# A change to a kernel

A Trainium2 kernel in raw Bass. Each change is traced through the code before it is run; then its result is given, and at the end why.

## The inputs

From the reference program:

~~~python
D_MODEL = 2048
BATCH = 1
SEQ = 512
DEPTH = 1
GRID_W = 64
ROPE_THETA = 10000.0
Q_BLOCK = 128
RMS_EPS = 1e-6
MLA_HEADS = 8
MLA_Q_RANK = 512
MLA_KV_RANK = 256
MLA_NOPE_DIM = 128
MLA_ROPE_DIM = 64
MLA_V_DIM = 128
GQA_HEADS = 8
GQA_KV_HEADS = 2
GQA_HEAD_DIM = 128
GQA_GROUP = GQA_HEADS // GQA_KV_HEADS
N_EXPERTS = 16
EC_CAPACITY = 2
EXPERT_FF = 1024
IN_WIDTHS = (
    MLA_Q_RANK,
    MLA_KV_RANK,
    MLA_ROPE_DIM,
    GQA_HEADS * GQA_HEAD_DIM,
    GQA_KV_HEADS * GQA_HEAD_DIM,
    GQA_KV_HEADS * GQA_HEAD_DIM,
    D_MODEL,
    D_MODEL,
)
IN_COLS = sum(IN_WIDTHS)
IN_SPLITS = tuple(int(s) for s in np.cumsum(IN_WIDTHS)[:-1])
kernel_name = "hybrid_mla_gqa_axial_ec_moe_encoder"
_drawn_inputs = setup_inputs
def setup_inputs(seed: int = 0) -> dict:
    key = jax.random.key(seed)
    ks = jax.random.split(key, 24)
    f32 = jnp.float32
    L = DEPTH
    def w(k, shape, fan_in):
        return jax.random.normal(k, shape, f32) * (fan_in ** -0.5)
    def gain(k, shape):
        return 1.0 + 0.02 * jax.random.normal(k, shape, f32)
    return {
        "x": jax.random.normal(ks[0], (BATCH, SEQ, D_MODEL), f32),
        "c": jax.random.normal(ks[1], (BATCH, D_MODEL), f32),
        "w_ada": w(ks[2], (L, D_MODEL, 6 * D_MODEL), D_MODEL),
        "b_ada": 0.02 * jax.random.normal(ks[3], (L, 6 * D_MODEL), f32),
        "g_mix": gain(ks[4], (L, D_MODEL)),
        "w_in": w(ks[5], (L, D_MODEL, IN_COLS), D_MODEL),
        "g_cq": gain(ks[6], (L, MLA_Q_RANK)),
        "g_ckv": gain(ks[7], (L, MLA_KV_RANK)),
        "w_uq": w(ks[8], (L, MLA_Q_RANK, MLA_HEADS * (MLA_NOPE_DIM + MLA_ROPE_DIM)), MLA_Q_RANK),
        "w_ukv": w(ks[9], (L, MLA_KV_RANK, MLA_HEADS * (MLA_NOPE_DIM + MLA_V_DIM)), MLA_KV_RANK),
        "g_qn": gain(ks[10], (L, GQA_HEAD_DIM)),
        "g_kn": gain(ks[11], (L, GQA_HEAD_DIM)),
        "w_br_a": w(ks[12], (L, MLA_HEADS * MLA_V_DIM, D_MODEL), MLA_HEADS * MLA_V_DIM),
        "w_br_b": w(ks[13], (L, GQA_HEADS * GQA_HEAD_DIM, D_MODEL), GQA_HEADS * GQA_HEAD_DIM),
        "w_out": w(ks[14], (L, D_MODEL, D_MODEL), D_MODEL),
        "g_ffn": gain(ks[15], (L, D_MODEL)),
        "w_router": w(ks[16], (L, D_MODEL, N_EXPERTS), D_MODEL),
        "w_e_gate": w(ks[17], (L, N_EXPERTS, D_MODEL, EXPERT_FF), D_MODEL),
        "w_e_up": w(ks[18], (L, N_EXPERTS, D_MODEL, EXPERT_FF), D_MODEL),
        "w_e_down": w(ks[19], (L, N_EXPERTS, EXPERT_FF, D_MODEL), EXPERT_FF),
        "g_final": gain(ks[20], (D_MODEL,)),
    }
def setup_inputs(seed=0):
    import zlib
    import numpy as np
    out = dict(_drawn_inputs(seed))
    spreads = {}
    factors = {'g_mix': 6.085,
     'g_cq': 8.0,
     'g_ckv': 8.0,
     'g_qn': 8.0,
     'g_kn': 7.905,
     'g_ffn': 2.917,
     'g_final': 2.875}
    for name, (base, spread) in spreads.items():
        noise = np.random.default_rng([zlib.crc32(name.encode()), seed]).standard_normal(out[name].shape)
        drawn = base * np.exp(spread * noise) if base else spread * noise
        out[name] = __import__('jax').numpy.asarray(drawn.astype(out[name].dtype))
    for name, factor in factors.items():
        out[name] = (out[name] * factor).astype(out[name].dtype)
    return out
~~~

## The kernel

This version passes the check below. Parts that the changes do not touch are left out, as marked.

~~~python
import math
from contextlib import ExitStack
import numpy as np
import concourse.bass as bass
from concourse import mybir
P = 128
D = 2048
S = 512
T = S // P
KD = D // P
QR, KVR, ROPE, DH = 512, 256, 64, 128
HM, HG, KVG = 8, 8, 2
# ... lines 13 to 21 left out
ADA_W, NADA = 1024, 4
ADA_BLOCKS = 6 * D // ADA_W
ADA_FIRST = 4
# ... lines 25 to 29 left out
SC_USES = 20 // NADA + 2
# ... lines 31 to 41 left out
ROWS = 4
KG = KD // ROWS
DJ = ROWS // 2
STEPS = KD // 2
# ... lines 46 to 48 left out
SCALES = ((0, 2), (2, 2), (4, 4), (8, 4), (12, 4))
C_ID, C_FOLD, C_IOTA, C_QTAB = 0, 128, 192, 256
C_KC, C_KS, C_GC, C_GS, C_TRI, C_QSIN, C_END = 768, 896, 1024, 1280, 1536, 1664, 2176
def shape_constants():
# ... lines 53 to 65 left out
    k[:, C_TRI:C_QSIN] = np.triu(np.ones((P, P)))
# ... lines 67 to 75 left out
def encoder_block(nc, x, c, w_ada, b_ada, g_mix, w_in, g_cq, g_ckv, w_uq, w_ukv, g_qn, g_kn,
# ... lines 77 to 80 left out
    ds = bass.ds
# ... lines 82 to 90 left out
    w_router_v = w_router[0].rearrange("(k p j) n -> p k j n", p=P, j=ROWS)
    w_gate_v = w_e_gate[0].rearrange("e (k p j) n -> k p e (j n)", p=P, j=ROWS)
    w_up_v = w_e_up[0].rearrange("e (k p j) n -> k p e (j n)", p=P, j=ROWS)
# ... lines 94 to 97 left out
    with ctx:
        KB = 1024
# ... lines 100 to 108 left out
        def at(region, offset, name, shape, dt=F32):
            size = 4 * math.prod(shape[1:])
            assert offset + size <= sizes[region], (name, offset, size)
            return nc.alloc_sbuf_tensor_at(name, shape, dt, offset=base[region] + offset)
        stage = at("ring", 0, "stage", [P, NSTAGE, 2, W])
        w_hi = at("ring", 32 * KB, "w_hi", [P, NSPLIT, 2, W], F32R)
        w_lo = at("ring", 40 * KB, "w_lo", [P, NSPLIT, 2, W], F32R)
# ... lines 116 to 121 stand in the diff
        sh_tiles = [sh_tile[:, i, :] for i in range(4)] + [ada_tile[:, i, :] for i in range(NADA)]
        sh_acc = [at("B", (29 + 4 * i) * KB, f"sh_acc{i}", [P, ADA_W]) for i in range(2)]
        sc_rows = at("B", 0, "sc_rows", [P, W])
        wq = at("ada", 0, "wq", [P, 2, 4, 192])
        q_rot = at("ada", 6 * KB, "q_rot", [P, S])
# ... lines 127 to 143 left out
        first_scale = at("A", 0, "first_scale", [P, 8, ADA_W])
# ... lines 145 to 246 left out
        ones = small("ones", [P, P])
        modcol = small("modcol", [P, 96])
        bcol = small("bcol", [P, 96])
# ... lines 250 to 270 left out
        ffn_rows = at("B", 33 * KB, "ffn_rows", [3 * KG, P, ROWS])
        bank = [ctx.enter_context(nc.psum_tensor(f"bank{i}", [P, W], F32)) for i in range(8)]
# ... lines 273 to 280 left out
        ada_full = [sem(f"ada_full{i}") for i in range(NADA)]
        ada_done, ada_col_done, ada_col_ready = sem("ada_done"), sem("ada_col_done"), sem("ada_col_ready")
        act_seq, dve_seq = sem("act_seq"), sem("dve_seq")
# ... lines 284 to 288 left out
        sc_used, sc_rows_ready, sc_col_done, sh_done = sem("sc_used"), sem("sc_rows_ready"), sem("sc_col_done"), sem("sh_done")
# ... lines 290 to 322 left out
        def scale_slot(m):
# ... lines 324 to 329 left out
            return ada_tile[:, m % NADA, :], ada_full[m % NADA], 16 if m < 12 else 16 * ((m - 16) // NADA) + 32
# ... lines 331 to 345 left out
            return qg_hi[:, :], qg_lo[:, :], None
        def weights_split(H):
            return 6 * (H // 2) + 4 * (H % 2)
        def split_of(H, part):
            order = ("uqr", "uq", "uk", "uv") if H == 0 else ("uq", "uk", "uv", "uqr")
# ... lines 351 to 356 stand in the diff
        def wait_bank(eng, blk, b, n_end):
            if b < 3:
                eng.wait_ge(acc_done, 3 * blk + b + 1)
            else:
                eng.wait_ge(chunk_used, n_end + NSPLIT)
        @block.sync
        def _(sp):
# ... lines 364 to 367 left out
            def load_ada(m, k, r):
                sp.wait_ge(ada_done, m + 1)
                sp.dma_start(ada_tile[:, k % NADA, :], w_ada_v[:, k, ds(r * ADA_W, ADA_W)]).then_inc(ada_full[k % NADA], 16)
# ... lines 371 to 376 left out
            sp.dma_start(ffn_rows[0:KG, :, :], g_ffn[0].rearrange("(k p j) -> k p j", p=P, j=ROWS)).then_inc(rows_in, 16)
            sp.dma_start(ffn_rows[KG:3 * KG, :, :], b_ada[0, 3 * D:5 * D].rearrange("(k p j) -> k p j", p=P, j=ROWS)).then_inc(rows_in, 16)
            sc_count, sh_count = [0], [0]
            def load_scale(n):
                for _ in range(n):
                    m = sc_count[0]
                    sc_count[0] += 1
                    if m >= 20:
                        sp.wait_ge(sc_used, m - NADA + 1)
# ... lines 386 to 392 left out
                    sp.dma_start(tile.rearrange("p (k n) -> p k n", k=ks), w_ada_v[:, k:k + ks, col:col + ADA_W // ks]).then_inc(full, 16)
            def load_shift(n):
                for _ in range(n):
# ... lines 396 to 399 left out
                    if m >= KD + 8:
                        sp.wait_ge(sh_done, m - 7)
                    elif m >= KD + 4:
                        sp.wait_ge(sc_used, 32)
                    elif m >= 4:
                        sp.wait_ge(sh_done, m - 3)
                    i, full, _ = shift_slot(m)
                    sp.dma_start(sh_tiles[i], w_ada_v[:, m % KD, ADA_W * (m // KD):ADA_W * (m // KD + 1)]).then_inc(full, 16)
# ... lines 408 to 471 left out
            def load_ada_at(r, c8):
                for k in ADA_AT[c8]:
                    load_ada(KD * (r - ADA_FIRST) + k, k, r)
            sp.wait_ge(sh_done, 2 * KD)
            def load_gate(j, c8):
                load_chunk(N_GATE + 8 * j + c8, c8, w_in_v[:, 2 * c8:2 * c8 + 2, ds(LAT + GQ + W * j, W)])
            def load_branches(first, end):
                for c in range(first, end):
# ... lines 480 to 482 left out
            for c8 in range(8):
# ... lines 484 to 487 left out
                load_ada_at(ADA_FIRST, c8)
# ... lines 489 to 503 left out
            with sp.Fori(2, 7) as j:
# ... lines 505 to 514 left out
            def head_weights(b, H):
                sp.dma_start(wq[:, b, :, :], w_uq_v[:, :, ds(H * 192, 192)]).then_inc(hw_full[b], 16)
                sp.dma_start(wkv[:, b, :, :], w_ukv_v[:, :, ds(H * 256, 256)]).then_inc(hw_full[b], 16)
            sp.wait_ge(ada_done, NADA + KD * (ADA_BLOCKS - ADA_FIRST))
# ... lines 519 to 525 left out
            def load_gates(ab, j):
                sp.dma_start(sg_in[:, ab, :, :], sig_v[:, ds(KD * ab + 4 * j, 4), :]).then_inc(sg_full[ab], 16)
# ... lines 528 to 532 left out
            with sp.Fori(1, 4) as j:
                for c4 in range(4):
                    load_chunk(N_BR + 8 * j + c4, c4, w_bra_v[:, 2 * c4:2 * c4 + 2, ds(W * j, W)])
                sp.wait_ge(acc_free, G_BR + 8 * j)
                load_gates(0, j)
                for c4 in range(4):
                    load_chunk(N_BR + 8 * j + 4 + c4, 4 + c4, w_brb_v[:, 2 * c4:2 * c4 + 2, ds(W * j, W)])
# ... lines 540 to 543 left out
            sp.dma_start(w_rt[:, :, :].rearrange("p (k j) n -> p k j n", j=ROWS), w_router_v).then_inc(wr_in, 16)
# ... lines 545 to 548 left out
            with sp.Fori(1, 4) as j:
                for c8 in range(8):
                    load_chunk(N_OUT + 8 * j + c8, c8, w_out_v[:, 2 * c8:2 * c8 + 2, ds(W * j, W)])
            def load_first_chunk(c):
                stage_of, step, e = c // (2 * STEPS), c % (2 * STEPS) // 2, c % 2
                src = (w_gate_v, w_up_v, w_down_v)[stage_of][step // 2][:, e:e + 1, step % 2 * 4 * W:(step % 2 + 1) * 4 * W]
                slot = e_slot[expert_slot(0, c)]
                sp.dma_start(slot[:, :, :].rearrange("p j n -> p (j n)").unsqueeze(1), src).then_inc(expert_full(0, c)[0], 16)
            def load_wide_chunk(p, m):
                stage_of, g, e = m // (2 * KG), m % (2 * KG) // 2, m % 2
                src = (w_gate_v, w_up_v, w_down_v)[stage_of][g][:, ds(2 * p + e, 1), :]
# ... lines 560 to 566 left out
            def load_last_chunk(c):
                step, e = (c - 4 * STEPS) // 2, c % 2
                slot = e_slot[expert_slot(PAIRS - 1, c)]
                expert = 2 * (PAIRS - 1) + e
                if step < STEPS // 2:
                    rows = slice(step % 2 * 2, step % 2 * 2 + 2)
                    dst, src = slot[:, :, :], w_down_last_v[step // 2, expert, :, rows, 0:2 * W]
                else:
                    jd, u = 2 + (step - STEPS // 2) // 2, step % 2
# ... lines 576 to 600 left out
            with sp.Fori(2, PAIRS - 1) as p:
# ... lines 602 to 619 left out
        def _(pe):
            mm = nc.tensor.matmul
# ... lines 622 to 624 left out
            def row_columns():
# ... lines 626 to 628 left out
                for j in range(ROWS):
                    last = nc.tensor.transpose(bank[5][:, 160 + 3 * KG * j:160 + 3 * KG * (j + 1)], ffn_rows[:, :, j], ident[0:3 * KG, 0:3 * KG])
                last.then_inc(cols_done, 1)
            def ada_columns(i, done, count, ada_acc=ada_acc, by_rows=False):
                pe.wait_ge(done, count)
                pe.wait_ge(ada_col_ready, i + 1)
                for i in range(8):
                    at_col = (8 // ROWS * (i % ROWS) + i // ROWS if by_rows else i) * P
                    piece = (ada_cols if by_rows else ada_acc)[:, at_col:at_col + P]
                    last = mm(bank[7][:, i:i + 1], piece, ones[:, 0:1], start=True, stop=True)
# ... lines 639 to 646 stand in the diff
                        before(cc)
                    if ready is not None:
                        pe.wait_ge(ready_hi or ready, ready_from + 2 * cc + 2)
                    pe.wait_ge(hi_ready, n0 + cc + 1)
                    s = (k0 // 2 + cc) % NSPLIT
                    for b in range(4):
                        if beside is not None:
                            beside(cc, b)
                        if cc == 0:
                            pe.wait_ge(acc_free, (g0 if free_from is None else free_from) + b + 1)
                        passes = [(act_hi, w_hi), (act_lo, w_hi), (act_hi, w_lo)]
                        for i, (a, w) in enumerate(passes):
                            if b == 0 and i == 1 and ready_hi is not None:
# ... lines 660 to 662 left out
                            for kk in range(2):
                                first = cc == 0 and i == 0 and kk == 0
                                end = cc == (end_at or chunks) - 1 and i == 2 and kk == 1
                                k = 2 * cc + kk + k0
                                if weights_stationary:
                                    last = mm(bank[b][:, :], w[:, s, kk, b * P:(b + 1) * P], a[:, k, :], start=first, stop=end)
                                else:
                                    last = mm(bank[b][:, :], a[:, k, b * P:(b + 1) * P], w[:, s, kk, :], start=first, stop=end)
# ... lines 671 to 674 left out
            def scale_half(h, u):
# ... lines 676 to 679 left out
                for j in range(4):
                    last = mm(bank[6 + h][32 * j:32 * j + 32, 0:W // 2], sil32[:, 4 * u + j, :], tile[:, j * (W // 2):(j + 1) * (W // 2)],
                              start=u == 0, stop=u == 3)
                last.then_inc(sc_used, 1)
            def scale_unit(q, u):
                m = 8 * q + 2 * u
                for j in range(4):
# ... lines 687 to 689 left out
                    last = mm(bank[7][32 * j:32 * j + 32, :], sil32[:, 4 * u + j, :], tile[:, j % 2 * W:(j % 2 + 1) * W], start=u == 0, stop=u == 3)
                last.then_inc(sc_used, 2)
            def scale_columns(r):
                pe.wait_ge(sc_rows_ready, r + 1)
                for i in range(SCALES[r][1]):
                    last = mm(bank[7 if r else 6][:, i:i + 1], sc_rows[:, i * P:(i + 1) * P], ones[:, 0:1], start=True, stop=True)
                last.then_inc(sc_col_done, 1)
            def latent_chunk(n, between):
# ... lines 698 to 701 left out
                for b in range(4):
# ... lines 703 to 709 left out
                    for i, (a, w) in enumerate([(hT_hi, w_hi), (hT_lo, w_hi), (hT_hi, w_lo)]):
# ... lines 711 to 714 left out
                        for kk in range(2):
                            first = cc == 0 and i == 0 and kk == 0 and not (second and b != 2)
                            end = cc == 7 and i == 2 and kk == 1 and not (second and b < 2)
                            for acc, w0, w1 in parts:
                                last = mm(acc, a[:, 2 * cc + kk, b * P:(b + 1) * P], w[:, s, kk, w0:w1], start=first, stop=end)
# ... lines 720 to 744 left out
            for b in (4, 5):
                mm(bank[b][:, :], ident[:, :], zeros[:, :], start=True, stop=False)
# ... lines 747 to 773 left out
            def correction(cc):
# ... lines 775 to 779 left out
                for j in range(4):
                    last = mm(bank[4 + half][32 * j:32 * j + 32, 0:HALF], sh32[:, 4 * u + j, :], cor_tile[cc % NCOR][:, j, :],
                              start=u == 0, stop=u == 3)
                last.then_inc(cor_used, 1)
            def correction_rows(cc):
                if cc == 0:
                    pe.wait_ge(cor_rows_ready, 2)
                    for half, b in ((0, 6), (1, 4)):
                        mm(bank[b][:, 0:HALF], ones[:, :], cor_rows[:, half, :], start=True, stop=True).then_inc(cor_done, 1)
# ... lines 789 to 803 stand in the diff
                last.then_inc(pro_done, 1)
            def head_columns(h):
                return lambda t: zg[:, t, h * DH:(h + 1) * DH]
            def first_item(i):
                if i == 0:
                    pe.wait_ge(zpost_ready, 2)
# ... lines 810 to 813 left out
                elif i == 6:
                    transpose_item(i, 4, lambda t: kr2[:, t, :])
                else:
                    transpose_item(i, 4 + i % 2, head_columns(HG if i == KEYS0 else 0))
            def first_items(cc):
                first_item(cc)
# ... lines 820 to 826 stand in the diff
                return last
            def three(a_hi, a_lo, b_hi, b_lo):
                return [(a_hi, b_hi), (a_lo, b_hi), (a_hi, b_lo)]
            def by_k(n, pick):
                return [pick(k)[i] for i in range(3) for k in range(n)]
            def query_bank(i):
                return bank[4 + i % 2][:, :]
            def project(i):
# ... lines 835 to 847 left out
                else:
                    pe.wait_ge(ada_col_ready, ADA_BLOCKS - 1)
# ... lines 850 to 896 left out
            def times_v(a, kt):
# ... lines 898 to 904 left out
                mm(bank[4][:, :], v, pT[:, kt % 2, :], start=kt == 0, stop=kt == 3).then_inc(pv_done, 1)
# ... lines 906 to 937 left out
            def gate_row(q, diag):
                pe.wait_ge(diag_ready, q + 1)
                mm(bank[5][:, :], ones[:, :], diag[:, :, :], start=True, stop=True).then_inc(row_done, 1)
# ... lines 941 to 957 left out
            with pe.Fori(1, 4) as j:
                branch_blocks(j)
            def x1_channels(t, k):
                return x1[:, t, :].rearrange("q (k p j) -> q k p j", p=P, j=ROWS)[:, k // ROWS, :, k % ROWS]
# ... lines 962 to 1010 left out
            def gate_rows(tiles):
                for q in tiles:
                    pe.wait_ge(diag_ready, 5 + q)
                    mm(bank[q][:, :], ones[:, :], diag1[q][:, :, :], start=True, stop=True).then_inc(row_done, 1)
# ... lines 1015 to 1029 left out
            mm(bank[7][:, 64:64 + NE], shiftT[:, :], ident[0:NE, 0:NE], start=True, stop=True).then_inc(shift_done, 1)
# ... lines 1031 to 1167 left out
            def pe_pair(p, first, last_pair):
                if first:
                    for step in range(STEPS):
                        if step == 0:
                            pe.wait_ge(row_ready, 8)
                        pe.wait_ge(xg_ready, step + 1)
# ... lines 1174 to 1242 left out
            for t in range(T):
                pe.wait_ge(scat_added, 16 * (PAIRS - 1) + 8 + t + 1)
                mm(bank[4 + t][:, :], selT[:, t * P:(t + 1) * P].bitcast(F32), y32[3][:, :], start=True, stop=True).then_inc(scat_done, 1)
        @block.scalar
        def _(act):
            A = nc.scalar.activation
            def hi(n, c, width=W):
                act.wait_ge(stage_full[c % NSTAGE], 2 * (n - c % NSTAGE) + 16)
                act.wait_ge(chunk_used, n + 1)
                A(w_hi[:, c % NSPLIT, :, 0:width], stage[:, c % NSTAGE, :, 0:width], ACT.Copy).then_inc(hi_ready, 1)
            def load_table(function):
                A(unused[:, :], ones[:, 0:1], function)
# ... lines 1255 to 1260 left out
            def transposed_x(t):
                for i in range(1 if t < T - 1 else 2):
                    act.wait_ge(xT_done, 4 * t + i + 1)
                    A(xT[:, 4 * i:4 * i + 4, t * P:(t + 1) * P], bank[i][:, :].rearrange("p (k q) -> p k q", k=4), ACT.Copy).then_inc(xT_act, 1)
# ... lines 1265 to 1275 left out
            A(sc_rows[:, 0:W // 2], bank[6][:, 0:W // 2], ACT.Copy).then_inc(sc_rows_ready, 1)
            def scaled_hi(r):
# ... lines 1278 to 1281 left out
                for k in range(SCALES[r][0], sum(SCALES[r])):
                    A(hT_hi[:, k, :], xT[:, k, :], ACT.Copy, scale=a1[:, k:k + 1]).then_inc(hT_hi_ready, 1)
            def shifted_hi(k):
                act.wait_ge(ada_col_ready, 2 + k // 8)
                act.wait_ge(hT_lo_ready, k + 1)
                A(xT[:, k, :], xT[:, k, :], ACT.Identity, scale=a1[:, k:k + 1], bias=modcol[:, k:k + 1]).then_inc(h32_ready, 1)
                act.wait_ge(h32_ready, k + 1)
                act.wait_ge(chunk_used, N_Z + k // 2 * 2 + 2 + NSPLIT)
                A(hT_hi[:, k, :], xT[:, k, :], ACT.Copy).then_inc(hT_hi_ready, 1)
            def latent_hi(n):
                hi(N_Z + n, n, (QR, KVW)[n % 2])
            for r, (first, end) in enumerate(((0, 1), (1, 3), (3, 5), (5, 9), (9, 13))):
                for n in range(first, end):
# ... lines 1295 to 1300 left out
            for b in range(4):
                wait_bank(act, 0, b, N_Z + 15)
                A(zc[:, b, 0:QR], bank[b][:, :], ACT.Copy).then_inc(acc_free, 1)
            hi(N_Z + 16, 0)
            wait_bank(act, 1, 3, N_Z + 16)
            for b in range(3):
                A(zc[:, b, QR:LAT], bank[4 + b][:, 0:KVW], ACT.Copy).then_inc(acc_free, 1)
            A(zc[:, 3, QR:QR + W - KVW], bank[4][:, KVW:W], ACT.Copy)
            A(zc[:, 3, QR + W - KVW:LAT], bank[5][:, KVW:2 * KVW + KVW - W], ACT.Copy).then_inc(acc_free, 1)
# ... lines 1310 to 1312 left out
            def latent_squares(col, size, stat, first):
                for t in range(T):
                    act.wait_ge(act_seq, first + t)
# ... lines 1316 to 1322 left out
            for j in range(3):
# ... lines 1324 to 1336 left out
                for b in range(4):
                    wait_bank(act, 2 + j, b, N_Z + 24 + 8 * j)
                    A(zg[:, b, W * j:W * (j + 1)], bank[b][:, :], ACT.Copy).then_inc(acc_free, 1)
# ... lines 1340 to 1342 left out
            def latent_normalised(t):
                last = A(zc[:, t, QR:QR + KVR], zc[:, t, QR:QR + KVR], ACT.Copy, scale=zr[:, 13, t:t + 1])
                if t == T - 1:
                    last.then_inc(zpost_ready, 1)
            def item_hi(i):
# ... lines 1348 to 1350 left out
                if gain is None:
                    A(dst, src, ACT.Copy).then_inc(pro_hi, 1)
                else:
                    A(dst, src, ACT.Copy, scale=gain).then_inc(pro_hi, 1)
            def head_uq_hi(H):
# ... lines 1356 to 1360 left out
                A(uq_hi[:, :, :], wq[:, H % 2, :, 0:P], ACT.Copy).then_inc(hw_hi, 1)
            def head_uqr_hi(H):
# ... lines 1363 to 1368 left out
                A(uqr_hi[:, :, :, :].rearrange("p k e n -> p e k n"), wq[:, :, :, P:P + ROPE], ACT.Copy).then_inc(hw_hi, 1)
            def head_ukv_hi(H):
                if H == 0:
                    act.wait_ge(chunk_used, N_BR + 2)
                A(uk_hi[:, H % 2, :, :], wkv[:, H % 2, :, 0:P], ACT.Copy).then_inc(hw_hi, 1)
# ... lines 1374 to 1380 stand in the diff
                        if cc == 2:
                            item_hi(0)
                        item_hi(cc - 1)
                        if cc == 7:
                            item_hi(7)
                            item_hi(8)
                    if first and cc < 6:
                        head_squares(2, cc - 2)
                    if first and cc == 6:
                        act.wait_ge(act_seq, 4 + 8 + 48)
# ... lines 1391 to 1396 stand in the diff
                    A(sig[:, b, :], bank[b][:, :], ACT.Sigmoid).then_inc(acc_free, 1)
                    if b == 0 and not last_block:
                        hi(N_GATE + 8 + 8 * j, 0)
                    act.wait_ge(acc_free, G_GATE + 4 * j + b + 5)
# ... lines 1401 to 1413 stand in the diff
                    act.wait_ge(nmax_ready, 4 * a + qb + 1)
                    A(probs[b][:, qb, :], bank[qb][:, :], ACT.Exp, bias=nmax[:, b, 4 + qb:5 + qb], scale=zr[:, head, qb:qb + 1],
                      accum_out=rsum[:, b, qb:qb + 1]).then_inc(exp_done, 1)
            def normalise(a):
                b = a % 2
                act.wait_ge(rinv_seq, a + 1)
                for qb in range(4):
                    last = A(probs[b][:, qb, :], probs[b][:, qb, :], ACT.Copy, scale=rsum[:, b, 4 + qb:5 + qb])
                last.then_inc(p_ready, 1)
            def output_hi(a):
                k = a // 2 if a % 2 else HM + a // 2
                act.wait_ge(pv_done, 4 * a + 4)
                A(oT_hi[:, k, :], bank[4][:, :], ACT.Copy).then_inc(o_hi, 1)
            def head_inputs(i):
                pair = 1 - i % 2
                if pair:
                    act.wait_ge(proj_lo, rests(i) + 1)
                    A(qr_hi[:, :], q_rot[:, :], ACT.Copy).then_inc(proj_hi, 1)
                    act.wait_ge(proj_lo, rests(i) + 2)
                    A(qr2_hi[:, :], bank[5][:, :], ACT.Copy).then_inc(proj_hi, 1)
                act.wait_ge(proj_done, projected(i) + pair + 1)
                A(qn_hi[:, :], bank[4 + i % 2][:, :], ACT.Copy).then_inc(proj_hi, 1)
# ... lines 1436 to 1438 left out
                A(kn_hi[:, :], bank[7][:, :], ACT.Copy).then_inc(proj_hi, 1)
                if i % 2 == 0:
                    for half in range(2):
                        act.wait_ge(proj_done, projected(i) + 4 + half)
                        A(v_sb[:, 2 * half:2 * half + 2, :, :], bank[6 - half][:, :].rearrange("p (t e d) -> p t e d", t=2, e=2),
                          ACT.Copy).then_inc(proj_hi, 1)
# ... lines 1445 to 1479 left out
            def merged_hi(tiles, n):
                act.wait_ge(chunk_used, n + NSPLIT)
                for k in tiles:
                    act.wait_ge(mT_ready, k + 1)
                    A(mT_hi[:, k, :], mT[:, k, :], ACT.Copy).then_inc(m_hi, 1)
            for cc in range(3, 10):
                hi(N_BR + cc, cc % 8)
            with act.Fori(1, 3) as j:
# ... lines 1488 to 1500 left out
            def square_out(j, t):
# ... lines 1502 to 1504 left out
                A(junk3[:, :], x1[:, t, ds(W * j, W)], ACT.Square, accum_out=ssq2[:, t, ds(j, 1)]).then_inc(sq2_seq, 1)
# ... lines 1506 to 1509 left out
            with act.Fori(1, 3) as j:
# ... lines 1511 to 1515 left out
            for t in range(T):
                square_out(3, t)
                if t < 3:
                    act.wait_ge(h2T_done, 12 + t + 1)
                    act.wait_ge(logit_done, 3)
                    A(h2T[t][:, :], bank[4 + t % 2][:, :], ACT.Copy).then_inc(h2T_act, 1)
# ... lines 1522 to 1524 left out
            A(logits_sb[:, :], bank[6][:, :], ACT.Copy).then_inc(h2T_act, 1)
            def normalised(t):
                A(xn[:, t, :].rearrange("q (k j p) -> q k j p", j=ROWS, p=P), x1[:, t, :].rearrange("q (k p j) -> q k j p", p=P, j=ROWS),
                  ACT.Copy, scale=rstd[:, 12 + t:13 + t]).then_inc(xn2_ready, 1)
# ... lines 1529 to 1535 left out
            for q in range(4):
                act.wait_ge(row_done, 5 + q)
                A(gt_row[:, q * W:(q + 1) * W], bank[q][:, :], ACT.Copy).then_inc(row_ready, 1)
            def first_tokens(g):
                act.wait_ge(gather_done, g + 1)
                for i in range(2):
                    k = 2 * g + i
                    last = A(xgT[:, k, :, :], bank[4 + g % 4][:, i * P:(i + 1) * P].rearrange("p (e c) -> p e c", e=2), ACT.Identity,
                             scale=a1[:, k:k + 1], bias=modcol[:, 48 + k:49 + k])
                last.then_inc(xg_ready, 1)
            def tokens(p, u, b):
                act.wait_ge(gather_done, STEPS + 4 * (p - 1) + u + 1)
                for i in range(4):
                    k = 4 * u + i
                    last = A(xgT[:, k, :, :], bank[b][:, i * P:(i + 1) * P].rearrange("p (e c) -> p e c", e=2), ACT.Identity,
                             scale=a1[:, k:k + 1], bias=modcol[:, 48 + k:49 + k])
                last.then_inc(xg_ready, 1)
            def y_round(p, jd):
# ... lines 1554 to 1556 left out
                A(y_hi[jd % 2][:, :], y32[jd][:, :], ACT.Copy).then_inc(yhi_ready, 1)
# ... lines 1558 to 1567 left out
            def act_pair(p, first, last_pair):
                if first:
# ... lines 1570 to 1580 left out
                A(selT[:, :], bank[4][:, :], ACT.Copy).then_inc(selT_ready, 1)
                if not last_pair:
                    tokens(p + 1, 0, 4)
                for j in range(2):
                    act.wait_ge(tr_done, 2 * p + j + 1)
                    A(heT[:, 4 * j:4 * j + 4, :], bank[6 + j][:, :].rearrange("p (f c) -> p f c", f=4), ACT.Copy)\
# ... lines 1587 to 1594 left out
            with act.Fori(1, PAIRS - 1) as p:
# ... lines 1596 to 1608 left out
        def _(dve):
            V = nc.vector
            seq = [0]
            def link(ins):
                seq[0] += 1
                ins.then_inc(dve_seq, 1)
                dve.wait_ge(dve_seq, seq[0])
            def lo(n, c, width=W):
                dve.wait_ge(hi_ready, n + 1)
                V.tensor_tensor(w_lo[:, c % NSPLIT, :, 0:width], stage[:, c % NSTAGE, :, 0:width],
                                w_hi[:, c % NSPLIT, :, 0:width].bitcast(F32), ALU.subtract).then_inc(lo_ready, 1)
            dve.sem_inc(lo_ready, NSTAGE)
            dve.sem_inc(ada_done, NADA)
            dve.sem_inc(ada_col_done, 1)
            dve.sem_inc(ada_col_ready, 1)
            for s in sig_out:
# ... lines 1625 to 1630 stand in the diff
            dve.wait_ge(sigc_ready, 1)
            V.tensor_tensor(siluc[:, :], siluc[:, :], bank[4][:, 0:16], ALU.mult).then_inc(siluc_ready, 1)
            dve.wait_ge(siluc_ready, 2)
            V.tensor_copy(sil32[:, :, 0:1], siluc[:, :].unsqueeze(2)).then_inc(siluc_ready, 1)
            def columns():
                dve.wait_ge(cols_done, 2)
                V.tensor_copy(pcol[:, :], bank[5][:, 0:38]).then_inc(cols_ready, 1)
                V.tensor_copy(bcol[:, :], bank[5][:, 64:160]).then_inc(cols_ready, 1)
                dve.wait_ge(cols_ready, 2)
                ffn_cols = bank[5][:, 160:160 + 3 * KD].rearrange("p (j s k) -> p s k j", j=ROWS, s=3)
                V.tensor_copy(pcol[:, 16:32].rearrange("p (k j) -> p k j", j=ROWS), ffn_cols[:, 0, :, :]).then_inc(cols_ready, 1)
                V.tensor_copy(bcol[:, 48:80].rearrange("p (s k j) -> p s k j", s=2, j=ROWS), ffn_cols[:, 1:3, :, :]).then_inc(cols_ready, 1)
# ... lines 1643 to 1656 left out
            def shift_steps(n):
                for _ in range(n):
# ... lines 1659 to 1663 left out
                    if k == 0:
                        V.tensor_scalar(sh_acc[half][:, :], sh_tiles[i], siluc[:, 0:1], None, ALU.mult).then_inc(sh_done, 1)
                    else:
                        dve.wait_ge(sh_done, m)
                        V.scalar_tensor_tensor(sh_acc[half][:, :], sh_tiles[i], siluc[:, k:k + 1], sh_acc[half][:, :],
                                               ALU.mult, ALU.add).then_inc(sh_done, 1)
            shift_count = [0]
            def ada_step(k, r, by_rows=False):
                m = KD * (r - ADA_FIRST) + k
                dve.wait_ge(ada_full[k % NADA], 16 * (SC_USES + 4 * (r - ADA_FIRST) + k // NADA + 1))
                if k == 0:
                    dve.wait_ge(ada_col_done, r - 1)
                    V.tensor_scalar(ada_acc[:, :], ada_tile[:, 0, :], siluc[:, 0:1], None, ALU.mult).then_inc(ada_done, 1)
                else:
                    dve.wait_ge(ada_done, m + NADA)
                    out_acc, tile, acc = ada_acc[:, :], ada_tile[:, k % NADA, :], ada_acc[:, :]
                    if by_rows and k == KD - 1:
# ... lines 1681 to 1689 stand in the diff
                V.tensor_copy(sc_rows[:, 0:width], bank[7 if r else 6][:, 0:width]).then_inc(sc_rows_ready, 1)
            def scale_part(r):
                dve.wait_ge(sc_col_done, r + 1)
                k, n = SCALES[r]
                link(V.scalar_tensor_tensor(modcol[:, 16 + k:16 + k + n], bank[7 if r else 6][:, 0:n], 1.0, bcol[:, 16 + k:16 + k + n],
                                            ALU.add, ALU.add))
                V.tensor_tensor(a1[:, k:k + n], modcol[:, 16 + k:16 + k + n], pcol[:, k:k + n], ALU.mult).then_inc(a1_ready, 1)
            def scaled_lo(r):
                for k in range(SCALES[r][0], sum(SCALES[r])):
                    dve.wait_ge(hT_hi_ready, k + 1)
                    dve.wait_ge(a1_ready, r + 1)
                    V.scalar_tensor_tensor(hT_lo[:, k, :], xT[:, k, :], a1[:, k:k + 1], hT_hi[:, k, :].bitcast(F32),
                                           ALU.mult, ALU.subtract).then_inc(hT_lo_ready, 1)
            def shifted_lo(first, end):
                for k in range(first, end):
                    dve.wait_ge(hT_hi_ready, KD + k + 1)
                    V.tensor_tensor(hT_lo[:, k, :], xT[:, k, :], hT_hi[:, k, :].bitcast(F32), ALU.subtract).then_inc(hT_lo_ready, 1)
# ... lines 1707 to 1735 left out
            ada_finish(0, 0)
# ... lines 1737 to 1753 left out
            ada_finish(1, 1)
# ... lines 1755 to 1762 left out
            V.tensor_copy(sh32[:, :, 0:1], modcol[:, 0:KD].unsqueeze(2)).then_inc(sh32_ready, 1)
# ... lines 1764 to 1768 left out
            def add_correction(half):
                dve.wait_ge(cor_done, half + 1)
                for t in range(T):
                    part = zc[:, t, HALF * half:HALF * (half + 1)]
                    V.tensor_tensor(part, part, bank[(6, 4)[half]][:, 0:HALF], ALU.add).then_inc(cor_added, 1)
            for cc in range(8):
# ... lines 1775 to 1777 left out
                for k in ADA_AT[cc]:
                    ada_step(k, ADA_FIRST)
            ada_finish(ADA_FIRST - 2, ADA_FIRST)
            def rotated(x1_, x2_, tables, tmp):
                for dst, x, table in zip(tmp, (x1_, x2_, x1_, x2_), tables):
                    last = V.tensor_tensor(dst, x, table, ALU.mult)
                link(last)
                V.tensor_tensor(x1_, tmp[0], tmp[1], ALU.subtract)
                return V.tensor_tensor(x2_, tmp[2], tmp[3], ALU.add)
            def rope_tables():
# ... lines 1788 to 1791 left out
                link(last)
            def rope_queries(t):
                z5 = zg[:, t, 0:HG * DH].rearrange("p (h r d) -> p h r d", h=HG, r=2)
                tables = [table[:, t, :, :].unsqueeze(1).broadcast_to([P, HG, 2, 32]) for table in rope_q]
                link(rotated(z5[:, :, :, 0:32], z5[:, :, :, 32:64], tables, [r[:, :, :, :] for r in r_q]))
            def rope_latent():
# ... lines 1798 to 1801 left out
                link(last)
                V.tensor_tensor(kr2[:, :, 0:32], r_kr[0][:, :, :], r_kr[1][:, :, :], ALU.subtract)
                for o in (32, 64):
                    V.tensor_tensor(kr2[:, :, o:o + 32], r_kr[2][:, :, :], r_kr[3][:, :, :], ALU.add)
                link(V.tensor_tensor(kr2[:, :, 96:128], r_kr[1][:, :, :], r_kr[0][:, :, :], ALU.subtract))
            def keys_normalised():
                k4 = zg[:, :, HG * DH:(HG + KVG) * DH].rearrange("p t (h d) -> p t h d", h=KVG)
                link(V.tensor_tensor(k4, k4, zr[:, HG:HG + KVG, :].rearrange("p h t -> p t h").unsqueeze(3).broadcast_to([P, T, KVG, DH]), ALU.mult))
# ... lines 1810 to 1812 left out
            def rope_part(cc):
# ... lines 1814 to 1820 left out
                elif cc == 6:
                    link(rope_keys(0))
                else:
                    rope_keys(1).then_inc(zpost_ready, 1)
            def item_lo(i):
# ... lines 1826 to 1829 left out
                if gain is None:
                    V.tensor_tensor(dst, src, hi_part, ALU.subtract).then_inc(pro_ready, 1)
                else:
                    V.scalar_tensor_tensor(dst, src, gain, hi_part, ALU.mult, ALU.subtract).then_inc(pro_ready, 1)
            def head_uq_lo(H):
                dve.wait_ge(hw_hi, split_of(H, "uq"))
                V.tensor_tensor(uq_lo[:, :, :], wq[:, H % 2, :, 0:P], uq_hi[:, :, :].bitcast(F32), ALU.subtract).then_inc(hw_lo, 1)
            def head_uqr_lo(H):
                dve.wait_ge(hw_hi, split_of(H, "uqr"))
                V.tensor_tensor(uqr_lo[:, :, :, :].rearrange("p k e n -> p e k n"), wq[:, :, :, P:P + ROPE],
                                uqr_hi[:, :, :, :].bitcast(F32).rearrange("p k e n -> p e k n"), ALU.subtract).then_inc(hw_lo, 1)
            def head_ukv_lo(H):
                dve.wait_ge(hw_hi, split_of(H, "uk"))
                V.tensor_tensor(uk_lo[:, H % 2, :, :], wkv[:, H % 2, :, 0:P], uk_hi[:, H % 2, :, :].bitcast(F32), ALU.subtract).then_inc(hw_lo, 1)
                if H % 2 == 0:
                    dve.wait_ge(hw_hi, split_of(H, "uv"))
                    V.tensor_tensor(uv_lo[:, :, :, :].rearrange("p k e n -> p e k n"), wkv[:, :, :, P:2 * P],
                                    uv_hi[:, :, :, :].bitcast(F32).rearrange("p k e n -> p e k n"), ALU.subtract).then_inc(hw_lo, 1)
            def gate_block(j, r, last_block=False, by_rows=False):
                for cc in range(8):
                    if cc < 7 or not last_block:
                        lo(N_GATE + 1 + 8 * j + cc, cc + 1)
                    if last_block:
                        if cc == 1:
                            item_lo(0)
                        if cc:
                            item_lo(cc)
                        if cc == 7:
                            item_lo(8)
                    if r is None:
                        rope_part(cc)
                    if isinstance(j, int) and j == 0 and cc == 6:
                        dve.wait_ge(zstd_ready, 1)
                        link(V.reciprocal(zr[:, 0:14, :], zr[:, 0:14, :]))
                        V.tensor_scalar(zr[:, 0:HG, :], zr[:, 0:HG, :], GQA_SCALE, None, ALU.mult)
                        link(V.tensor_scalar(zr[:, 12, :], zr[:, 12, :], MLA_SCALE, None, ALU.mult))
                        dve.sem_inc(zr_ready, 1)
                    if r is not None:
# ... lines 1868 to 1874 stand in the diff
                gate_block(j, j + 4, by_rows=True)
            gate_block(6, 10)
            gate_block(7, 11, True)
            def negative_max(a, head, blocks):
                b = a % 2
# ... lines 1880 to 1884 left out
            def output_lo(a):
                k = a // 2 if a % 2 else HM + a // 2
                dve.wait_ge(o_hi, a + 1)
                V.tensor_tensor(oT_lo[:, k, :], bank[4][:, :], oT_hi[:, k, :].bitcast(F32), ALU.subtract).then_inc(o_lo, 1)
# ... lines 1889 to 1897 left out
            def head_rests(i):
                n = rests(i)
                if i % 2 == 0:
# ... lines 1901 to 1910 left out
                    V.tensor_tensor(qr_lo[:, :], q_rot[:, :], qr_hi[:, :].bitcast(F32), ALU.subtract).then_inc(proj_lo, 1)
                    dve.wait_ge(proj_hi, n + 2)
                    V.tensor_tensor(qr2_lo[:, :], bank[5][:, :], qr2_hi[:, :].bitcast(F32), ALU.subtract).then_inc(proj_lo, 1)
                    n += 2
                dve.wait_ge(proj_hi, n + 1)
                V.tensor_tensor(qn_lo[:, :], bank[4 + i % 2][:, :], qn_hi[:, :].bitcast(F32), ALU.subtract).then_inc(proj_lo, 1)
                dve.wait_ge(proj_hi, n + 2)
                V.tensor_tensor(kn_lo[:, :], bank[7][:, :], kn_hi[:, :].bitcast(F32), ALU.subtract).then_inc(proj_lo, 1)
# ... lines 1919 to 1962 left out
            def gate_diag(col, dst):
                V.tensor_tensor(dst[:, :, :], ident[:, :].unsqueeze(1).broadcast_to([P, 4, P]),
                                modcol[:, ds(col, 4)].unsqueeze(2).broadcast_to([P, 4, P]), ALU.mult).then_inc(diag_ready, 1)
            def gate_row(q, j):
                dve.wait_ge(row_done, q + 1)
                V.tensor_copy(gt_row[:, ds(j * W, W)], bank[5][:, :]).then_inc(row_ready, 1)
            def merged_lo(k):
                dve.wait_ge(m_hi, k + 1)
                V.tensor_tensor(mT_lo[:, k, :], mT[:, k, :], mT_hi[:, k, :].bitcast(F32), ALU.subtract).then_inc(m_lo, 1)
            def branch_block(j, last_block, first_lo=1):
                gate_diag(32 + 4 * j, diag0)
                for half in range(2):
                    n0 = N_BR + 8 * j + 4 * half
                    g0 = G_BR + 8 * j + 4 * half
                    for cc in range(first_lo if half == 0 else 1, 4):
                        lo(n0 + cc, 4 * half + cc)
                        if last_block and half == 1 and cc >= 2:
# ... lines 1980 to 1984 left out
                    for b in range(4):
                        wait_bank(dve, G_BR // 4 + 2 * j + half, b, n0 + 4)
                        m_b = mT[:, ds(4 * j + b, 1), :]
# ... lines 1988 to 1991 left out
                        else:
                            V.tensor_tensor(m_tmp[:, :].unsqueeze(1), prod, gate, ALU.mult).then_inc(acc_free, 1)
                            dve.wait_ge(acc_free, g0 + b + 5)
                            V.tensor_tensor(m_b, m_b, m_tmp[:, :].unsqueeze(1), ALU.add).then_inc(mT_ready, 1)
# ... lines 1996 to 1999 left out
            with dve.Fori(1, 3) as j:
# ... lines 2001 to 2010 left out
            def add_out(j, n_next):
                for b in range(4):
                    wait_bank(dve, G_OUT // 4 + j, b, N_OUT + 8 * j + 8)
                    V.tensor_tensor(m_tmp[:, :], bank[b][:, :], gt_row[:, ds(W * j, W)], ALU.mult).then_inc(acc_free, 1)
                    dve.wait_ge(acc_free, G_OUT + 4 * j + b + 5)
                    V.tensor_tensor(x1[:, b, ds(W * j, W)], x1[:, b, ds(W * j, W)], m_tmp[:, :], ALU.add).then_inc(x1_ready, 1)
# ... lines 2017 to 2039 left out
            V.tensor_scalar(shiftT[:, :], ones[0:NE, :], bank[7][0:NE, 0:1], None, ALU.mult).then_inc(shift_ready, 1)
# ... lines 2041 to 2051 left out
            V.tensor_reduce(ssq[:, 4:8], ssq2[:, :, :], AX.X, ALU.add).then_inc(std2_ready, 1)
# ... lines 2053 to 2061 left out
            V.tensor_tensor(slots[:, :, 0:NE], slots[:, :, 0:NE], lmx[:, 0:4].unsqueeze(2).broadcast_to([P, T, NE]),
                            ALU.subtract).then_inc(lsub_ready, 1)
# ... lines 2064 to 2081 left out
            V.tensor_scalar(limits[:, 0, :], ones[0:NE, :], limit[0:NE, 0:1], None, ALU.mult).then_inc(choice_ready, 1)
            link(V.tensor_scalar(top_le[:, :], top_all[:, :], limit[:, 0:1], 0.0, ALU.is_le, ALU.add, accum_out=limit[:, 1:2]))
            V.tensor_scalar(limits[:, 1, :], ones[0:NE, :], limit[0:NE, 1:2], None, ALU.mult).then_inc(choice_ready, 1)
# ... lines 2085 to 2114 left out
            def add_scattered_tile(p, jd, t):
                dve.wait_ge(scat_done, 16 * p + 4 * jd + t + 1)
                V.tensor_tensor(x1[:, t, jd * W:(jd + 1) * W], x1[:, t, jd * W:(jd + 1) * W], bank[4 + t][:, :],
                                ALU.add).then_inc(scat_added, 1)
# ... lines 2119 to 2164 left out
            def square_sum(t):
                dve.wait_ge(sq2_seq, 16 + 12 + t + 1)
                V.tensor_reduce(ssq[:, 8 + t:9 + t], ssq2[:, t, :], AX.X, ALU.add).then_inc(std3_ready, 1)
# ... lines 2168 to 2215 left out
~~~

## The check

Each version is built for the chip and then run in the instruction-level simulator with its race detector on. The run must end, and the outputs must be finite and agree with the reference within bounds. A version can fail by a data race, a semaphore race, a deadlock, NaN or inf, wrong values, a read of memory that it has not written, or a refusal by the build. The simulator fills memory that was never written with NaN and refuses most reads of bytes that still belong to an earlier tile.

## Change 1, to the kernel above

~~~diff
--- before.py
+++ after.py
@@ -116,6 +116,9 @@
         ada_tile = at("ada", 0, "ada_tile", [P, NADA, ADA_W])
         ada_acc = at("ada", 16 * KB, "ada_acc", [P, ADA_W])
         ada_cols = at("A", 70 * KB, "ada_cols", [P, ADA_W])
+        ada_hi = at("A", 74 * KB, "ada_hi", [P, ADA_W], F32R)
+        ada_lo = at("A", 70 * KB, "ada_lo", [P, ADA_W], F32R)
+        ones_r = at("A", 78 * KB, "ones_r", [P, 2], F32R)
         sil32 = at("ada", 16 * KB, "sil32", [P, KD, 32])
         zeros = at("ada", 18 * KB, "zeros", [P, W])
         sh_tile = at("B", 13 * KB, "sh_tile", [P, 4, ADA_W])
@@ -351,6 +354,8 @@
             return weights_split(H) + order.index(part) + 1
         def projected(i):
             return 7 * (i // 2) + 5 * (i % 2)
+        def ada_split(r):
+            return len(SCALES) + r - ADA_FIRST, 2 * KD + r - ADA_FIRST
         def rests(i):
             return 8 * (i // 2) + 6 * (i % 2)
         block = ctx.enter_context(nc.Block())
@@ -639,8 +644,14 @@
                 last.then_inc(ada_col_done, 1)
             def shift_columns(half):
                 ada_columns(half, sh_done, KD * (half + 1), sh_acc[half])
-            def later_columns(r, by_rows=False):
-                ada_columns(r - 2, ada_done, KD * (r - ADA_FIRST + 1) + NADA, by_rows=by_rows)
+            def split_columns(r, by_rows=False):
+                pe.wait_ge(sh_done, ada_split(r)[1])
+                pe.wait_ge(ada_col_ready, r - 1)
+                for i in range(8):
+                    at_col = (8 // ROWS * (i % ROWS) + i // ROWS if by_rows else i) * P
+                    mm(bank[7][:, 2 * i:2 * i + 2], ada_hi[:, at_col:at_col + P], ones_r[:, :], start=True, stop=False)
+                    last = mm(bank[7][:, 2 * i:2 * i + 2], ada_lo[:, at_col:at_col + P], ones_r[:, :], start=False, stop=True)
+                last.then_inc(ada_col_done, 1)
             def dense_block(n0, g0, chunks, k0, act_hi, act_lo, weights_stationary, ready=None, ready_from=0, before=None, free_from=None, end_at=None, ready_hi=None, beside=None):
                 for cc in range(chunks):
                     if before is not None:
@@ -789,15 +800,15 @@
             dense_block(N_Z + 16, G_Z + 8, 8, 0, hT_hi, hT_lo, False, ready=hT_lo_ready, ready_from=KD, ready_hi=hT_hi_ready, beside=shift_ahead, free_from=G_Z + 4)
             dense_block(N_Z + 24, G_Z + 12, 8, 0, hT_hi, hT_lo, False, before=correction)
             dense_block(N_Z + 32, G_Z + 16, 8, 0, hT_hi, hT_lo, False, before=correction_rows)
-            later_columns(ADA_FIRST)
+            ada_columns(ADA_FIRST - 2, ada_done, KD + NADA)
             dense_block(N_GATE, G_GATE, 8, 0, hT_hi, hT_lo, True)
-            later_columns(ADA_FIRST + 1)
+            split_columns(ADA_FIRST + 1)
             dense_block(N_GATE + 8, G_GATE + 4, 8, 0, hT_hi, hT_lo, True)
             with pe.Fori(2, 6) as j:
                 dense_block(N_GATE + 8 * j, G_GATE + 4 * j, 8, 0, hT_hi, hT_lo, True)
-                later_columns(j + 4, True)
+                split_columns(j + 4, True)
             dense_block(N_GATE + 48, G_GATE + 24, 8, 0, hT_hi, hT_lo, True)
-            later_columns(10)
+            split_columns(10)
             def transpose_item(i, b, src):
                 for t in range(T):
                     last = nc.tensor.transpose(bank[b][:, t * P:(t + 1) * P], src(t), ident[:, :])
@@ -820,7 +831,7 @@
                 if cc == 7:
                     first_item(8)
             dense_block(N_GATE + 56, G_GATE + 28, 8, 0, hT_hi, hT_lo, True, before=first_items)
-            later_columns(11)
+            split_columns(11)
             def split_product(acc, operands, start, stop):
                 for n, (stationary, moving) in enumerate(operands):
                     last = mm(acc, stationary, moving, start=start and n == 0, stop=stop and n == len(operands) - 1)
@@ -1374,7 +1385,7 @@
                 if H % 2 == 0:
                     act.wait_ge(hw_full[1], 32 * (H // 2 + 1))
                     A(uv_hi[:, :, :, :].rearrange("p k e n -> p e k n"), wkv[:, :, :, P:2 * P], ACT.Copy).then_inc(hw_hi, 1)
-            def gate_block(j, first, last_block=False):
+            def gate_block(j, first, last_block=False, r=None, by_rows=False):
                 for cc in range(2, 8):
                     hi(N_GATE + 8 * j + cc, cc)
                     if last_block:
@@ -1391,6 +1402,9 @@
                         A(zr[:, 0:12, :], zssq[:, 0:12, :], ACT.Sqrt, bias=eps_c[:, :], scale=1.0 / DH)
                         A(zr[:, 12, :], zssq[:, 12, :], ACT.Sqrt, bias=eps_c[:, :], scale=1.0 / QR)
                         A(zr[:, 13, :], zssq[:, 13, :], ACT.Sqrt, bias=eps_c[:, :], scale=1.0 / KVR).then_inc(zstd_ready, 1)
+                if r is not None:
+                    act.wait_ge(ada_done, KD * (r - ADA_FIRST + 1) + NADA)
+                    A(ada_hi[:, :], (ada_cols if by_rows else ada_acc)[:, :], ACT.Copy).then_inc(sc_rows_ready, 1)
                 for b in range(4):
                     wait_bank(act, G_GATE // 4 + j, b, N_GATE + 8 + 8 * j)
                     act.wait_ge(sig_out[b], 16 * j + 16)
@@ -1401,13 +1415,15 @@
                     act.dma_start(sig_v[:, ds(4 * j + b, 1), :], sig[:, b:b + 1, :]).then_inc(sig_out[b], 16)
                 if not last_block:
                     hi(N_GATE + 9 + 8 * j, 1)
-            gate_block(0, True)
+            gate_block(0, True, r=ADA_FIRST + 1)
             act.wait_ge(zr_ready, 1)
             for t in range(T):
                 latent_normalised(t)
-            with act.Fori(1, 7) as j:
-                gate_block(j, False)
-            gate_block(7, False, True)
+            gate_block(1, False)
+            with act.Fori(2, 6) as j:
+                gate_block(j, False, r=j + 4, by_rows=True)
+            gate_block(6, False, r=10)
+            gate_block(7, False, True, r=11)
             def exponentials(a, head, blocks):
                 b = a % 2
                 for qb in blocks:
@@ -1625,6 +1641,7 @@
                 dve.sem_inc(s, 16)
             V.memset(ones[:, :], 1.0)
             V.memset(sil32[:, :, :], 0.0)
+            link(V.tensor_copy(ones_r[:, :], ones[:, 0:2]))
             V.memset(zeros[:, :], 0.0)
             V.memset(aff[:, :, NE:2 * NE], 0.0)
             V.memset(eps_c[:, :], EPS).then_inc(siluc_ready, 1)
@@ -1681,9 +1698,9 @@
                         out_acc = ada_cols[:, :].rearrange("q (j m) -> q m j", j=ROWS)
                         tile, acc = [a.rearrange("q (m j) -> q m j", j=ROWS) for a in (tile, acc)]
                     V.scalar_tensor_tensor(out_acc, tile, siluc[:, k:k + 1], acc, ALU.mult, ALU.add).then_inc(ada_done, 1)
-            def ada_finish(i, r):
+            def ada_finish(i, r, step=1):
                 dve.wait_ge(ada_col_done, i + 2)
-                V.tensor_tensor(modcol[:, ds(8 * r, 8)], bank[7][:, 0:8], bcol[:, ds(8 * r, 8)], ALU.add).then_inc(ada_col_ready, 1)
+                V.tensor_tensor(modcol[:, ds(8 * r, 8)], bank[7][:, 0:8 * step:step], bcol[:, ds(8 * r, 8)], ALU.add).then_inc(ada_col_ready, 1)
             def scale_rows(r):
                 dve.wait_ge(sc_used, 2 * sum(SCALES[r]))
                 width = P * SCALES[r][1]
@@ -1868,7 +1885,9 @@
                         for k in ADA_AT[cc]:
                             ada_step(k, r, by_rows)
                 if r is not None:
-                    ada_finish(r - 2, r)
+                    dve.wait_ge(sc_rows_ready, ada_split(r)[0])
+                    V.tensor_tensor(ada_lo[:, :], (ada_cols if by_rows else ada_acc)[:, :], ada_hi[:, :].bitcast(F32), ALU.subtract).then_inc(sh_done, 1)
+                    ada_finish(r - 2, r, 2)
             gate_block(0, ADA_FIRST + 1)
             gate_block(1, None)
             with dve.Fori(2, 6) as j:
~~~

### Trace

1. Hunks in order.
- Allocations: `ada_hi` at A 74 KB, `ada_lo` at A 70 KB (the bytes of `ada_cols`), `ones_r` at A 78 KB, all F32R.
- `ada_split(r)` returns thresholds for `sc_rows_ready` and `sh_done`.
- PE: `later_columns` becomes `split_columns` for r = 5 to 11, two matmuls per piece into bank 7 columns 2i:2i+2. r = 4 keeps `ada_columns`.
- ACT `gate_block` gains a wait on `ada_done` and a copy to `ada_hi` that increments `sc_rows_ready`. Its calls are split as 0, 1, 2..5, 6, 7.
- DVE start: `link(V.tensor_copy(ones_r[:, :], ones[:, 0:2]))`.
- DVE `ada_finish` gets a column step. DVE `gate_block` writes `ada_lo`, increments `sh_done`, then calls `ada_finish(r - 2, r, 2)`.

2. Space. `ada_hi` takes 4 KB, to 78 KB, and `ones_r` 8 bytes after it. The size of region A and its other tenants are in left-out lines, so neither fit nor overlap of 74 KB to 78 KB + 8 can be formed. `at` asserts the fit. `ones_r` has to survive from the start to r = 11, and what else uses that address is not printed.

3. Are the thresholds right? `sc_rows_ready`: ACT increments once for the r = 0 rows, and `scale_rows` increments once per later part, if it is called for 1 to 4. Those calls are left out. The total of 5 agrees with `len(SCALES)`. For r = 5 the wait is 6, for r = 6 it is 7, for r = 11 it is 12, and ACT adds exactly one for each. `sh_done` reaches 2 * 16 = 32 from the shift steps (SP waits for `2 * KD`), then 33 for r = 5, 36 for r = 8 and 39 for r = 11. Each sum needs all earlier increments, so no other increment can stand in for the missing one.

4. Do the column counters match? `ada_col_done` starts at 1 and is 4 after two shifts and r = 4. For r = 5, PE waits `ada_col_ready` >= 4, which is 1 plus finishes for 0, 1 and 2. `ada_finish(3, 5, 2)` waits `ada_col_done` >= 5, met by `split_columns(5)`. For r = 11 PE waits 10, and the finish waits 11. These agree.

5. Can a buffer be overwritten while read? ACT reads `ada_acc` or `ada_cols` at `ada_done` >= 16(r - 3) + 4, which is 36 for r = 5, after step k = 15. DVE writes `ada_lo` after ACT's increment. For `by_rows` this is in place over `ada_cols`, element for element, after ACT has read it. Step k = 0 of the next r waits `ada_col_done` >= r - 1, so PE has finished with both halves. ACT's next `ada_hi` write follows `ada_done`, and so follows that wait too. Closed.

6. PSUM. Each i opens with `start=True` and closes with `stop=True` on the same two columns before the next i. The Trainium skill's PSUM page says a `first_mm` clears bits, not data, across the bank. The completed pairs are not accumulated again, so they stand. `ada_finish` reads `0:16:2`, eight columns at fp32 step 2, a legal VectorE read with one PSUM input. Both matmul operands are F32R, with 128 stationary columns and a moving width of 2. Writers of `ada_hi`, `ada_lo` and `ones_r` all write under the F32R name. hi + lo times 1.0 restores the fp32 value, so the values hold.

7. Can ACT's new wait close a cycle? In block j, DVE at cc = 7 first runs `lo(N_GATE + 1 + 8 * j + 7, 8)`. That needs `hi_ready` for chunk N_GATE + 8j + 8. ACT makes it by `hi(N_GATE + 8 + 8 * j, 0)` inside b == 0, now placed after the wait on all 16 `ada_done` steps. DVE then runs the steps of `ADA_AT[7]`. If that entry holds any step, for j = 0 ACT waits for 36 while DVE waits for ACT's next hi, and both stand for ever. If `ADA_AT[7]` is empty, all steps are behind cc <= 6. Their `lo` operations need only chunks up to 7, whose hi parts ACT issued before the wait. `ADA_AT` is left out, so this stays possible and unproved. Block 7 skips the lo at cc = 7 and is safe.

8. With that entry empty, does the rest advance? ACT copies hi, takes bank 0 and issues the next hi. DVE finishes cc = 7, passes `sc_rows_ready`, writes lo and increments `sh_done`. PE has finished the dense block and runs the columns. No cycle there. Block 1 has no r on either side, and ACT's loop 2..5 with r = j + 4 matches DVE's.

9. DVE start, by neighbours: `V.memset(ones[:, :], 1.0)`, `V.memset(sil32[:, :, :], 0.0)`, then the copy reading `ones[:, 0:2]`. Who orders the read after the memset? The memset of `ones` has no `then_inc`, and nothing waits between it and the copy. `link` increments and waits only after the copy. The first increment that could cover the memset is the `siluc_ready` one on `eps_c`, later still.

10. Is queue order enough? The Trainium skill's Vector engine page says the drain does not make a same-engine read-after-write safe and that a semaphore is needed in AWS's compiler. It also measured that one intervening DVE op removed the stale read, and `sil32`'s memset is such an op. So silicon would likely give 1.0. A detector that orders accesses by semaphores alone still sees an unordered write and read. The printed code fits that rule: `columns` waits `cols_ready` >= 2 before rewriting `pcol`, although a `bcol` copy stands between; each `ada_step` and `scale_part` waits for its own predecessor. No printed same-engine read-after-write goes without a wait.

11. Does `link` shift anything? `seq[0]` is a Python count that rises with it, so later `link` waits remain consistent. Waits on `dve_seq` by other engines are not printed.

12. Weighing. The counters, bank use and hi/lo reuse hold. The unguarded read of `ones` is present on every schedule and comes at the very start, before any gate block. The cycle of step 7 depends on an unseen table and would come later. The main doubt is whether the detector accepts same-queue order with an op between. The forecast is a data race between the memset of `ones` and the copy into `ones_r`, with the deadlock as second candidate.

Verdict before the run: it fails with a data race (chance of passing: 29 in 100).

### Result

The version failed with a data race.

~~~text
RaceCondition: Single-core race (core 0)
READ(ones_221) without proper synchronization with prior op WRITE(ones_221) which is DVE instruction #1, but this READ is only synchronized with DVE instructions through #0.
Prior Instruction I-9877 : DVE Memset out=[dt.float32@ones_221_set:[[128, 128], [1, 128]]] mode=Const constant=1065353216 
Current Instruction I-9879 : DVE TensorCopy out=[dt.float32r@ones_r_57_set:[[2, 128], [1, 2]]] in=[dt.float32@ones_221_set:[[128, 128], [1, 2]]]  update:S[dve_seq]++1
~~~

## Trying a fix

Step 9 of the trace found this fault. The prior write is instruction #1, the Memset of `ones`, and the reader is the TensorCopy I-9879 into `ones_r`, synchronized only through #0. Its `link` acts afterwards. The copy belongs behind the printed wait for `siluc_ready` of 2, which covers the Memset.

~~~diff
--- before.py
+++ after.py
@@ -1642,5 +1642,4 @@
             V.memset(ones[:, :], 1.0)
             V.memset(sil32[:, :, :], 0.0)
-            link(V.tensor_copy(ones_r[:, :], ones[:, 0:2]))
             V.memset(zeros[:, :], 0.0)
             V.memset(aff[:, :, NE:2 * NE], 0.0)
@@ -1649,4 +1648,5 @@
             V.tensor_tensor(siluc[:, :], siluc[:, :], bank[4][:, 0:16], ALU.mult).then_inc(siluc_ready, 1)
             dve.wait_ge(siluc_ready, 2)
+            V.tensor_copy(ones_r[:, :], ones[:, 0:2])
             V.tensor_copy(sil32[:, :, 0:1], siluc[:, :].unsqueeze(2)).then_inc(siluc_ready, 1)
             def columns():
~~~

The increment on `eps_c` comes after the memset of `ones`, and the wait for 2 counts it, so the read is ordered. The next `sil32` copy increments after `ones_r` is written, and later DVE increments reach PE, so no extra `link` is needed and `dve_seq` returns to its old count. What remains is unseen: other tenants of region A at 70 to 78 KB, and a step in `ADA_AT[7]`, which would deadlock gate block 0. Chance of passing: 72 in 100.

The patched version passed the check.

The run confirms that waiting for `siluc_ready` of 2 before the copy removes the race, and that the version then ends with values in bounds; the patched version was not run on a chip. The patch cures the fault. It adds no wait and gives up no part of the change, but the copy now starts only after the `siluc` product. No other printed place needs the same repair.

## Why change 1 failed

The deciding rule comes from the message: place in the DVE queue does not order a read after a write, even with an instruction between. Before the change no printed DVE instruction in the start-up lines read `ones`. The first printed DVE read of it is the `shiftT` product, much later and behind many waits, so the memset needed no increment of its own.

On a chip harm is not expected. The Trainium skill's Vector engine page also refuses to treat the drain as making a same-engine read-after-write safe, but it measured that one intervening DVE operation removes the stale read, and the `sil32` memset is one. This exact pair on a chip: not run.

The trace in hindsight. Steps 9 and 10 decided it, by the real cause. One detail of step 9 is false: "The first increment that could cover the memset is the `siluc_ready` one". The copy's own `dve_seq` increment comes earlier in the queue, though still too late for its read.

The counts recompute: 33, 36 and 39 for `sh_done`, 36 for `ada_done`, 10 and 11 for the r = 11 columns.

Step 7's cycle rested on the left-out `ADA_AT`. The patched version keeps those lines and passed, so the cycle does not occur there. The same pass settles step 2's fit and overlap in the simulator. Step 12's doubt is settled: the detector does not accept DVE queue order with an operation between.

To carry over. When a change adds a VectorE instruction that reads what an earlier VectorE instruction wrote, look before the reader for an increment on the writer or on a later VectorE compute instruction and a wait on it, direct or through a chain of waits on other engines, or for an explicit drain. A wrapper that waits after the new instruction does not order that instruction's own reads.
